# A change to a kernel

A Trainium2 kernel in raw Bass. Each change is traced through the code before it is run; then its result is given, and at the end why.

## The inputs

From the reference program:

~~~python
D_MODEL = 1024
BATCH = 1
SEQ = 512
DEPTH = 2
DEC_BATCH = 1
DEC_SEQ = 64
PAST_LEN = 1024
CHUNK = 64
N_PREV_CHUNKS = 8
N_BAND = N_PREV_CHUNKS + 1
BAND_ROWS = N_PREV_CHUNKS * CHUNK
D_MIX = D_MODEL
HEADS_A = 8
HEAD_DIM_A = 64
WIDTH_A = HEADS_A * HEAD_DIM_A
HEADS_R = 4
HEAD_DIM_R = 128
WIDTH_R = HEADS_R * HEAD_DIM_R
N_PROJ = 3 * WIDTH_A + 4 * WIDTH_R
REL_CLIP = 2 * CHUNK
D_FF = -(-8 * D_MODEL // (3 * 256)) * 256
ROPE_BASE = 10000.0
RMS_EPS = 1e-6
GN_EPS = 1e-5
NEG_INF = -1e30
kernel_name = "hybrid_band_attn_retention_stream_step"
_drawn_inputs = setup_inputs
def setup_inputs(seed: int = 0) -> dict:
    key = jax.random.key(seed)
    ks = jax.random.split(key, 16)
    a_rows = min(BAND_ROWS, PAST_LEN)
    nrm = lambda k, shape, s: jax.random.normal(k, shape, jnp.float32) * s
    return {
        "x_prompt": nrm(ks[0], (BATCH, SEQ, D_MODEL), 1.0),
        "x_sample": nrm(ks[1], (DEC_BATCH, DEC_SEQ, D_MODEL), 1.0),
        "cache_a_k": nrm(ks[2], (DEPTH, DEC_BATCH, a_rows, HEADS_A, HEAD_DIM_A), 1.0),
        "cache_a_v": nrm(ks[3], (DEPTH, DEC_BATCH, a_rows, HEADS_A, HEAD_DIM_A), 1.0),
        "state_ret": nrm(ks[4], (DEPTH, DEC_BATCH, HEADS_R, HEAD_DIM_R, HEAD_DIM_R), 0.5),
        "norm_mix": 1.0 + nrm(ks[5], (DEPTH, D_MODEL), 0.02),
        "w_in": nrm(ks[6], (DEPTH, D_MODEL, N_PROJ), D_MODEL ** -0.5),
        "q_norm": 1.0 + nrm(ks[7], (DEPTH, HEAD_DIM_A), 0.02),
        "k_norm": 1.0 + nrm(ks[8], (DEPTH, HEAD_DIM_A), 0.02),
        "rel_table": nrm(ks[9], (DEPTH, HEADS_A, 2 * REL_CLIP + 1), 0.1),
        "ret_norm": 1.0 + nrm(ks[10], (DEPTH, WIDTH_R), 0.02),
        "w_out": nrm(ks[11], (DEPTH, D_MIX, D_MODEL), D_MIX ** -0.5),
        "norm_ffn": 1.0 + nrm(ks[12], (DEPTH, D_MODEL), 0.02),
        "w_gate": nrm(ks[13], (DEPTH, D_MODEL, D_FF), D_MODEL ** -0.5),
        "w_up": nrm(ks[14], (DEPTH, D_MODEL, D_FF), D_MODEL ** -0.5),
        "w_down": nrm(ks[15], (DEPTH, D_FF, D_MODEL), D_FF ** -0.5),
    }
def setup_inputs(seed=0):
    import zlib
    import numpy as np
    out = dict(_drawn_inputs(seed))
    spreads = {}
    factors = {'q_norm': 8.0,
     'k_norm': 2.693,
     'rel_table': 4.834,
     'ret_norm': 4.476,
     'norm_ffn': 2.759,
     'cache_a_k': 8.0,
     'cache_a_v': 8.0}
    for name, (base, spread) in spreads.items():
        noise = np.random.default_rng([zlib.crc32(name.encode()), seed]).standard_normal(out[name].shape)
        drawn = base * np.exp(spread * noise) if base else spread * noise
        out[name] = __import__('jax').numpy.asarray(drawn.astype(out[name].dtype))
    for name, factor in factors.items():
        out[name] = (out[name] * factor).astype(out[name].dtype)
    return out
~~~

## The kernel

This version passes the check below. Parts that the changes do not touch are left out, as marked.

~~~python
import concourse.bass as bass
from concourse import mybir
from contextlib import ExitStack
F32 = mybir.dt.float32
F32R = mybir.dt.float32r
ALU = mybir.AluOpType
ACT = mybir.ActivationFunctionType
P = 128
DEPTH = 2
D = 1024
KD = D // P
SEQ, DEC, PAST = 512, 64, 1024
TOK = SEQ + DEC
HALF = TOK // 2
QT = SEQ // P
TT = QT + 1
HA, DA = 8, 64
HR, DR = 4, 128
WA, WR = HA * DA, HR * DR
# ... lines 20 to 24 left out
U_IN = (3 * WA + 4 * WR) // P
U_OUT = D // P
U_GROUP = 2 * FT + U_OUT
U_LAYER = U_IN + U_OUT + GROUPS * U_GROUP
RING = 2
STRIP = 5 * P
# ... lines 31 to 35 left out
C_ID = 0
# ... lines 37 to 47 left out
def tok(t):
    return slice(t * P, t * P + rows(t))
def rows(t):
    return P if t < QT else DEC
def backwards(ap, n):
    dims = [list(d) for d in ap.ap]
    step, count = dims[-1]
    assert count == n
    dims[-1] = [-step, n]
    return bass.AP(tensor=ap.tensor, offset=ap.offset + step * (n - 1), ap=dims)
def build(nc, x_prompt, x_sample, cache_k, cache_v, state_in, norm_mix, w_in, q_norm, k_norm, rel_table,
# ... lines 59 to 61 left out
    with ctx:
        ROW = TOK * 4
        base = (nc.sbuf_base + 31) // 32 * 32
        A_X = base
        A_MIX = A_X + KD * ROW
        A_SH = A_MIX + 2 * KD * ROW
# ... lines 68 to 74 left out
        mix = place("mix", [P, KD, 2, TOK], F32R, A_MIX)
        qk = place("qk", [P, 2 * WA // P, TOK], F32, A_SH)
        kc_tok = place("kc_tok", [P, QT, P], F32, A_SH)
        kc_t = place("kc_t", [P, SEQ], F32, A_SH + SEQ * 4)
        vc_tok = place("vc_tok", [P, RING, QT, P], F32, A_SH + 2 * SEQ * 4)
        q_rev = place("q_rev", [P, WA // P, TOK], F32, A_SH + 8 * ROW)
# ... lines 81 to 127 left out
        ps = ctx.enter_context(nc.psum_tensor("ps", [P, 8, 512], F32))
        def sem(name):
            return ctx.enter_context(nc.semaphore(name))
        raw_loaded = [sem(f"raw_loaded{s}") for s in range(RING)]
        hi_done, lo_done, w_used, evacuated = sem("hi_done"), sem("lo_done"), sem("w_used"), sem("evacuated")
# ... lines 133 to 139 stand in the diff
        rms_stat, rms_root, rms_inv, rms_bcast, rms_row = (sem(n) for n in (
            "rms_stat", "rms_root", "rms_inv", "rms_bcast", "rms_row"))
        rope_rows = sem("rope_rows")
        qk_stat, qk_root, qk_inv, qk_bcast, qk_normed = (sem(n) for n in (
            "qk_stat", "qk_root", "qk_inv", "qk_bcast", "qk_normed"))
        ret_ready, tok_ps, tok_evac, g_silu = (sem(n) for n in ("ret_ready", "tok_ps", "tok_evac", "g_silu"))
        ka_out, va_out = sem("ka_out"), sem("va_out")
        strip_loaded = [sem(f"strip_loaded{s}") for s in range(RING)]
        strip_masked = sem("strip_masked")
        kc_loaded = sem("kc_loaded")
        vc_loaded = [sem(f"vc_loaded{s}") for s in range(RING)]
        kct_ps, kct_evac = sem("kct_ps"), sem("kct_evac")
        s_ps, biased, exped, pt_ps, pt_evac, pv_done = (sem(n) for n in (
            "s_ps", "biased", "exped", "pt_ps", "pt_evac", "pv_done"))
        sums_inv, o_normed, ot_ps, ot_out, ot_hi, ot_lo = (sem(n) for n in (
            "sums_inv", "o_normed", "ot_ps", "ot_out", "ot_hi", "ot_lo"))
        dmask_loaded = [sem(f"dmask_loaded{s}") for s in range(RING)]
        state_loaded = sem("state_loaded")
        kd_ps, kd_evac, r_ps, decayed, sv_done, qd_ready = (sem(n) for n in (
            "kd_ps", "kd_evac", "r_ps", "decayed", "sv_done", "qd_ready"))
        bn_parts, bn_done, gn_root, gn_inv, gn_normed, or_ps, or_done, or_hi, or_lo = (sem(n) for n in (
            "bn_parts", "bn_done", "gn_root", "gn_inv", "gn_normed", "or_ps", "or_done", "or_hi", "or_lo"))
        st_ps, st_sum, st_swapped, st_done = (sem(n) for n in ("st_ps", "st_sum", "st_swapped", "st_done"))
        st_stored = [sem(f"st_stored{s}") for s in range(RING)]
        gate_silu, act_f, act_hi, act_lo = (sem(n) for n in ("gate_silu", "act_f", "act_hi", "act_lo"))
        passed = {e.engine: sem(f"passed_{i}") for i, e in enumerate((nc.gpsimd, nc.scalar, nc.vector, nc.tensor))}
        y_ps, y_copied, y_out = sem("y_ps"), sem("y_copied"), sem("y_out")
        block = ctx.enter_context(nc.Block())
        ident = cst[:, C_ID:C_ID + P]
# ... lines 169 to 177 left out
        def wait_apart(eng, *waits):
            for semaphore, count in waits:
                eng.wait_ge(semaphore, count)
            eng.sem_inc(passed[eng.engine], 1)
        FIRST_OUT = U_IN
        FIRST_FFN = U_IN + U_OUT
        DOWN = 2 * FT
        ITEMS_A = [(h, t) for h in range(HA) for t in range(TT)]
        ITEMS_R = [(h, t) for h in range(HR) for t in range(TT)]
        NA, NR = len(ITEMS_A), len(ITEMS_R)
        STEPS_A = NA + 4
        FIRST_HALF = 3 * WA // P
# ... lines 190 to 197 stand in the diff
        def half_bank(i):
            return i % 2 if i < FIRST_R else 6 + i % 2
        @block.sync
        def _(sp):
# ... lines 202 to 206 left out
            def load(slot, n, src, k):
                sp.wait_ge(hi_done, n + 1)
                sp.wait_ge(lo_done, n + 1)
                sp.dma_start(w_raw[:, slot, 0:k, :], src).then_inc(raw_loaded[slot], 16)
            with sp.Fori(0, DEPTH) as l:
# ... lines 212 to 221 left out
                sp.wait_ge(tok_evac, 3 * TT * l + TT)
# ... lines 223 to 247 left out
        def _(pool):
# ... lines 249 to 252 left out
            with pool.Fori(0, DEPTH) as l:
                def load_strip(h):
# ... lines 255 to 257 left out
                    src = bass.AP(tensor=window.tensor, offset=window.offset, ap=[[1, P], [1, STRIP]])
# ... lines 259 to 298 left out
                for h in range(HR):
# ... lines 300 to 302 left out
                    for i, dst in enumerate((ns_prompt, ns_sample)):
                        pool.dma_start(dst[l, 0, h], st_out[:, h % RING, i, :]).then_inc(st_stored[h % RING], 16)
        @block.scalar
        def _(eng):
            def hi(slot, count, n, k):
                eng.wait_ge(raw_loaded[slot], count)
                eng.wait_ge(w_used, n + 1)
                nc.scalar.activation(w_hi[:, slot, 0:k, :], w_raw[:, slot, 0:k, :], ACT.Copy).then_inc(hi_done, 1)
            def norm_in(l, which, dst, k):
                eng.wait_ge(evacuated, x_count(l, which) + k + 1)
                nc.scalar.activation(dst[:, k, 0, :], x[:, k, :], ACT.Copy,
                                     scale=gain[:, which * KD + k:which * KD + k + 1]).then_inc(h_hi, 1)
            def square_in(l, which, sq, k):
                eng.wait_ge(evacuated, x_count(l, which) + k + 1)
# ... lines 317 to 323 left out
            def tok_copy(l, group, dst, t):
                eng.wait_ge(tok_ps, 3 * TT * l + TT * group + t + 1)
                nc.scalar.activation(dst[0:rows(t), t, :], ps[0:rows(t), 4 + t % 4, :], ACT.Copy).then_inc(tok_evac, 1)
            for l in range(DEPTH):
# ... lines 328 to 330 left out
                for i, src in enumerate((q_norm, k_norm)):
                    for half in range(2):
# ... lines 333 to 341 stand in the diff
                unit_hi(0)
                eng.wait_ge(gain_cur, l + 1)
                for k in range(KD):
                    norm_in(l, 0, mix, k)
# ... lines 346 to 353 stand in the diff
                    eng.wait_ge(evacuated, U_LAYER * l + n + EV + 1)
                    nc.scalar.activation(mix_sq[:, n, :], qk[:, n, :], ACT.Square).then_inc(sq_done, 1)
                for n in range(9, 12):
                    unit_hi(n)
# ... lines 358 to 361 left out
                nc.scalar.activation(qk_root_col[:, SEQ:TOK], ps[0:16, 7, 0:DEC], ACT.Sqrt, scale=1.0 / DA,
                                     bias=cst[0:16, C_EPS:C_EPS + 1]).then_inc(qk_root, 1)
                unit_hi(12)
                def half_unit(i):
                    if i % 2 == 0:
                        unit_hi(FIRST_HALF + i // 2 + 1)
                for i in range(PRE):
                    half_unit(i)
                    if i == 0:
                        for t in range(TT):
                            tok_copy(l, 0, va, t)
                for t in range(TT):
# ... lines 374 to 390 stand in the diff
                        continue
                    h, t = ITEMS_A[k]
                    r, w = rows(t), P * (t + 1) if t < QT else TOK
                    if k >= 2 * TT:
                        eng.wait_ge(sums_inv, HA * l + h - 1)
                    eng.wait_ge(biased, NA * l + k + 1)
# ... lines 397 to 402 left out
                def attn_hi(p):
                    eng.wait_ge(w_used, U_LAYER * l + U_IN + RING)
                    eng.wait_ge(ot_out, HA // 2 * l + p + 1)
                    nc.scalar.activation(mix[:, p, 0, :], q_rev[:, p, :], ACT.Copy).then_inc(ot_hi, 1)
                def ret_keys(h):
# ... lines 408 to 410 left out
                    for t in range(TT):
                        bank, c = (0, P * t) if t < QT else (1, 0)
                        last = nc.scalar.activation(kd_tok[0:rows(t), h % 2, t, :], ps[0:rows(t), bank, c:c + P], ACT.Copy,
# ... lines 414 to 420 left out
                def gate_silu_of(h):
                    eng.wait_ge(evacuated, U_LAYER * l + U_IN - HR + h + EV + 1)
                    nc.scalar.activation(gate[:, h, :], gate[:, h, :], ACT.Silu).then_inc(g_silu, 1)
# ... lines 424 to 449 stand in the diff
                    def group_hi(i, s, k=KD):
                        hi(s, 8 * U_LAYER * l + 8 * i + (8 * (FIRST_FFN + U_GROUP * g - s) + 16),
                           U_LAYER * l + i + (FIRST_FFN + U_GROUP * g), k)
                    def silu(f):
                        eng.wait_ge(evacuated, U_LAYER * l + 2 * f + (FIRST_FFN + U_GROUP * g + EV + 1))
                        nc.scalar.activation(work[:, 0, :], work[:, 0, :], ACT.Silu).then_inc(gate_silu, 1)
                    def act_high(f):
                        wait_apart(eng, (act_f, GROUPS * FT * l + f + (FT * g + 1)))
                        nc.scalar.activation(act[:, bass.ds(f, 1), 0, :].rearrange("p a b -> p (a b)"), work[:, 2, :],
                                             ACT.Copy).then_inc(act_hi, 1)
# ... lines 460 to 489 left out
        def _(dve):
# ... lines 491 to 499 left out
            def norm_lo(l, which, dst, k):
                dve.wait_ge(h_hi, 2 * KD * l + which * KD + k + 1)
                nc.vector.scalar_tensor_tensor(dst[:, k, 1, :], x[:, k, :], gain[:, which * KD + k:which * KD + k + 1],
                                               dst[:, k, 0, :].bitcast(F32), ALU.mult, ALU.subtract).then_inc(h_lo, 1)
# ... lines 504 to 512 left out
            def rms_rows(l, which):
                dve.wait_ge(rms_bcast, 2 * l + which + 1)
                nc.vector.tensor_copy(row_f[:, 0:SEQ], ps[:, 7, :])
                nc.vector.tensor_copy(row_f[:, SEQ:TOK], ps[:, 6, P:P + DEC]).then_inc(rms_row, 1)
                dve.wait_ge(rms_row, 2 * l + which + 1)
            dve.sem_inc(lo_done, RING)
            dve.sem_inc(evacuated, RING)
# ... lines 520 to 528 left out
            for k in range(KD):
                b = 4 + 2 * (k % 2)
                if k == KD // 2:
                    dve.wait_ge(gains_ps, 1)
                    nc.vector.tensor_copy(gains[:, 0:DEPTH, :], cols).then_inc(gains_set, 1)
                    dve.wait_ge(gains_set, 1)
                    nc.vector.tensor_scalar(gains[:, 0:DEPTH, 2 * KD], cols[:, :, 2 * KD], -(DA ** -0.5), None,
                                            ALU.mult).then_inc(gains_set, 1)
# ... lines 537 to 544 stand in the diff
                dve.wait_ge(gain_cur, l + 1)
                unit_lo(0)
                for k in range(KD):
                    norm_lo(l, 0, mix, k)
# ... lines 549 to 556 stand in the diff
                unit_lo(3)
                projected(U_LAYER * l + 2)
                nc.vector.tensor_tensor(halves(qk[:, 2, :]), ps[:, 4:6, 0:HALF], halves(row_f[:]), ALU.mult).then_inc(evacuated, 1)
                dve.wait_ge(const_in, 32)
                for dst, table in ((rcos, cos), (rsin, sin)):
                    nc.vector.tensor_tensor(dst[:, 0:SEQ], row_f[:, 0:SEQ], table, ALU.mult)
                    last = nc.vector.tensor_tensor(dst[:, SEQ:TOK], row_f[:, SEQ:TOK], table[:, 0:DEC], ALU.mult)
# ... lines 564 to 572 left out
                def half_unit(i):
                    n, half = FIRST_HALF + i // 2, i % 2
                    c = slice(HALF * half, HALF * half + HALF)
                    bank = ps[:, half_bank(i), 0:HALF]
                    if half == 0:
                        unit_lo(n + 1)
                        dve.wait_ge(half_ps, UNITS_H * l + n - FIRST_HALF + 1)
                    else:
                        projected(U_LAYER * l + n)
                    out = evacuated if half else half_out
                    if n < FIRST_HALF + 8:
                        if i >= 2:
                            dve.wait_ge(ret_ready, 16 * l + i - 1)
                        dst, H = qk_ret[:, n - FIRST_HALF, c], P // 2
                        nc.vector.tensor_tensor(dst, bank, rcos[:, c], ALU.mult)
                        nc.vector.tensor_tensor(vt[0:H, 0, c], bank[H:P, :], rsin[H:P, c], ALU.mult)
                        nc.vector.tensor_tensor(vt[H:P, 0, c], bank[0:H, :], rsin[0:H, c], ALU.mult).then_inc(out, 1)
                        dve.wait_ge(*(out, U_LAYER * l + n + EV + 1) if half else (out, UNITS_H * l + n - FIRST_HALF + 1))
                        nc.vector.tensor_tensor(dst, dst, vt[:, 0, c], ALU.add).then_inc(ret_ready, 1)
                    else:
                        j = n - FIRST_HALF - 8
                        if i == 16 + half:
                            dve.wait_ge(ret_ready, 16 * l + 16)
                        dst = vt[:, j, c] if j < 4 else gate[:, j - 4, c]
                        nc.vector.tensor_tensor(dst, bank, row_f[:, c], ALU.mult).then_inc(out, 1)
                def qk_normalise(i):
# ... lines 599 to 601 left out
                    src = (qk[:, j, 0:SEQ], qk[:, j, SEQ:TOK])
                    if j < 4:
# ... lines 604 to 606 left out
                        dst = backwards(q_rev[:, j, SEQ:TOK], DEC)
                    else:
                        nc.vector.scalar_tensor_tensor(src[0], src[0], g, ps[:, b, :], ALU.mult, ALU.mult)
                        dst = src[1]
# ... lines 611 to 619 left out
                def add_bias(k):
                    h, t = ITEMS_A[k]
                    r, w = rows(t), P * (t + 1) if t < QT else TOK
                    waits = [(s_ps, NA * l + k + 1)]
                    if t == 0:
                        waits.append((strip_masked, HA * l + h + 1))
                    if k >= 3:
                        waits.append((pt_ps, NA * l + k - 2))
                    wait_apart(dve, *waits)
                    if t < QT:
                        src, bias = ps[:, 2 + t % 2, 0:w], strip[:, h % RING, STRIP - w:STRIP]
                        dst = work[:, k % 3, 0:w]
                    else:
                        src, bias = ps[0:r, 2:4, 0:HALF], halves(strip[P - DEC:P, h % RING, 0:TOK])
                        dst = halves(work[0:r, k % 3, :])
                    nc.vector.tensor_tensor_reduce(out=dst, in0=src, in1=bias, scale=1.0, scalar=3e38, op0=ALU.add,
                                                   op1=ALU.min, accum_out=least[0:r, k % 4:k % 4 + 1]).then_inc(biased, 1)
                def probs_out(k):
                    h, t = ITEMS_A[k]
                    dve.wait_ge(pt_ps, NA * l + k + 1)
                    if k >= 2:
                        dve.wait_ge(pv_done, NA * l + k - 1)
# ... lines 642 to 647 left out
                def head_normalise(h):
                    dve.wait_ge(exped, NA * l + TT * (h + 1))
                    nc.vector.reciprocal(rsum[:, h % 2, 0:QT], sums[:, h % 2, 0:QT])
                    nc.vector.reciprocal(rsum[0:DEC, h % 2, QT:TT], sums[0:DEC, h % 2, QT:TT]).then_inc(sums_inv, 1)
                    dve.wait_ge(sums_inv, HA * l + h + 1)
                    dve.wait_ge(pv_done, NA * l + TT * (h + 1))
                    p, c = h // 2, DA * (h % 2)
                    if p >= RING:
                        dve.wait_ge(ot_ps, HA // 2 * l + p - 1)
                    nc.vector.tensor_tensor(o_tok[:, p % 2, 0:QT, c:c + DA],
                                            ps[:, 6 + h % 2, 0:QT * DA].rearrange("p (t d) -> p t d", t=QT),
                                            rsum[:, h % 2, 0:QT].unsqueeze(2).to_broadcast([P, QT, DA]), ALU.mult)
                    nc.vector.tensor_scalar(o_tok[0:DEC, p % 2, QT, c:c + DA], ps[0:DEC, 6 + h % 2, QT * DA:TT * DA],
                                            rsum[0:DEC, h % 2, QT:TT], None, ALU.mult).then_inc(o_normed, 1)
                def attn_lo(p):
# ... lines 663 to 672 stand in the diff
                        probs_out(k - 2)
                def mask_scores(k):
# ... lines 675 to 677 left out
                    dve.wait_ge(r_ps, NR * l + k + 1)
                    if t == 0:
                        dve.wait_ge(dmask_loaded[h % RING], 16 * HR // RING * l + 16 * (h // RING + 1))
                    if k >= 3:
                        dve.wait_ge(sv_done, NR * l + k - 2)
                    nc.vector.tensor_tensor(work[0:r, k % 3, 0:w], ps[0:r, 2 + k % 2, 0:w], dmask[0:r, h % RING, c:c + w],
                                            ALU.mult).then_inc(decayed, 1)
                def query_decay(h):
                    dve.wait_ge(ret_ready, 16 * l + 16)
                    if h >= RING:
                        dve.wait_ge(sv_done, NR * l + TT * (h - RING + 1))
# ... lines 689 to 692 left out
                def group_stats(h):
                    dve.wait_ge(sv_done, NR * l + TT * (h + 1))
# ... lines 695 to 712 left out
                def gated(h):
                    dve.wait_ge(or_ps, HR * l + h + 1)
                    dve.wait_ge(st_ps, HR * l + min(h + 2, HR))
                    dve.wait_ge(g_silu, HR * l + h + 1)
                    g = gain[:, 2 * KD + 2 + h:2 * KD + 3 + h]
                    nc.vector.scalar_tensor_tensor(gate[:, h, 0:SEQ], ps[:, 0, :], g, gate[:, h, 0:SEQ], ALU.mult, ALU.mult)
                    nc.vector.scalar_tensor_tensor(gate[:, h, SEQ:TOK], ps[:, 1, 0:DEC], g, gate[:, h, SEQ:TOK],
                                                   ALU.mult, ALU.mult).then_inc(or_done, 1)
                def gated_lo(h):
                    dve.wait_ge(or_hi, HR * l + h + 1)
                    nc.vector.tensor_tensor(mix[:, 4 + h, 1, :], gate[:, h, :], mix[:, 4 + h, 0, :].bitcast(F32), ALU.subtract).then_inc(or_lo, 1)
                def states(h):
                    H = P // 2
# ... lines 726 to 740 left out
                        last = nc.vector.scalar_tensor_tensor(st_out[:, h % RING, i, :], st_tmp[:, i, :], cst[:, c:c + 1],
                                                              st_swap[:, i, :], ALU.mult, ALU.add)
# ... lines 743 to 774 stand in the diff
                    if c > 1:
                        add_square(l, 1, ffn_sq, c - 1)
# ... lines 777 to 780 left out
                for g in range(GROUPS):
# ... lines 782 to 786 left out
                    def product(f):
                        dve.wait_ge(gate_silu, GROUPS * FT * l + f + (FT * g + 1))
                        dve.wait_ge(evacuated, U_LAYER * l + 2 * f + (first + 1 + EV + 1))
# ... lines 790 to 828 left out
                        group_lo(U_GROUP, 0)
                    add_to_x(U_LAYER * l + first + DOWN + U_OUT - 1, 1, U_OUT - 1)
# ... lines 831 to 836 stand in the diff
                    pe.wait_ge(evacuated, n + EV - 1)
                    bank = 2 * slot
                for k in range(nk):
                    if ready:
# ... lines 841 to 851 stand in the diff
                pe.wait_ge(sq_sum, (KD - 1) * (2 * l + which + 1))
                for t in range(TT):
                    last = nc.tensor.matmul(ps[0:rows(t), 6, t:t + 1], sq[:, 0, tok(t)], cst[:, C_ONE:C_ONE + 1],
                                            start=True, stop=True)
                last.then_inc(rms_stat, 1)
            def rms_spread(l, which):
                pe.wait_ge(rms_inv, 2 * l + which + 1)
                for t in range(TT):
                    r = rows(t)
                    dst = ps[:, 7, tok(t)] if t < QT else ps[:, 6, P:P + DEC]
                    last = nc.tensor.transpose(dst, inv[0:r, t:t + 1].to_broadcast([r, P]), ident[0:r, 0:r])
                last.then_inc(rms_bcast, 1)
            def to_tokens(l, group, tiles):
                for t in range(TT):
                    if t == 4:
                        wait_apart(pe, (tok_evac, 3 * TT * l + TT * group + 1))
# ... lines 868 to 870 left out
            pe.sem_inc(w_used, RING)
            pe.wait_ge(ident_in, 16)
            for k in range(KD):
                b = 4 + 2 * (k % 2)
                if k == KD // 2:
                    pe.wait_ge(gains_in, 16 * 7 * DEPTH)
                    n = DEPTH * GAINS
                    nc.tensor.transpose(ps[:, 0, 0:n], gain_rows, ident[0:n, 0:n]).then_inc(gains_ps, 1)
                if k % (KD // 2) == 0:
# ... lines 880 to 885 stand in the diff
                    last = nc.tensor.transpose(dst, stage[0:r, t, P * k:P * k + P], ident[0:r, 0:r])
# ... lines 887 to 892 stand in the diff
                def mix_ready(k):
                    pe.wait_ge(h_lo, 2 * KD * l + k + 1)
# ... lines 895 to 912 left out
                def half_unit(i):
                    n, half = FIRST_HALF + i // 2, i % 2
                    if half == 0:
                        pe.wait_ge(lo_done, U_LAYER * l + n + RING + 1)
                    if i < 2:
                        pe.wait_ge(evacuated, U_LAYER * l + n - 2 + EV + 1)
                    elif half == 0:
                        pe.wait_ge(half_out, UNITS_H * l + n - FIRST_HALF)
                    else:
                        pe.wait_ge(evacuated, U_LAYER * l + n - 1 + EV + 1)
                    for k in range(KD):
                        for j, (w, part) in enumerate(PASSES):
                            last = nc.tensor.matmul(ps[:, half_bank(i), 0:HALF], w[:, n % 2, k, :],
                                                    mix[:, k, part, HALF * half:HALF * half + HALF],
                                                    start=k == 0 and j == 0, stop=k == KD - 1 and j == 2)
                    last.then_inc(w_used if half else half_ps, 1)
# ... lines 929 to 935 left out
                for i in range(PRE):
                    half_unit(i)
                    if i == 0:
                        pe.wait_ge(evacuated, U_LAYER * l + 11 + EV + 1)
                        pe.wait_ge(qk_root, l + 1)
                        to_tokens(l, 0, vt)
                    elif i <= 4:
                        if i == 1:
                            pe.wait_ge(qk_inv, l + 1)
                            pe.wait_ge(tok_evac, 3 * TT * l + TT)
                        spread_roots(2 * i - 2)
                        spread_roots(2 * i - 1)
                pe.wait_ge(qk_normed, 8 * l + 8)
                to_tokens(l, 1, qk[:, 4:8, :])
# ... lines 950 to 958 stand in the diff
                    hr = head_rows(h)
                    q, keys = q_rev[hr, h // 2, tok(t)], qk[hr, 4 + h // 2, :]
                    waits = []
                    if t in (0, QT) and k:
# ... lines 963 to 972 stand in the diff
                        nc.tensor.matmul(ps[:, 2 + t % 2, 0:P * (t + 1)], q, keys[:, 0:P * (t + 1)],
                                         start=True, stop=True).then_inc(s_ps, 1)
                    else:
                        wait_apart(pe, *waits)
                        cached = kc_t[hr, :]
                        nc.tensor.matmul(ps[0:DEC, 2, 0:HALF], q, cached[:, 0:HALF], start=True, stop=True)
                        nc.tensor.matmul(ps[0:DEC, 3, 0:SEQ - HALF], q, cached[:, HALF:SEQ], start=True, stop=True)
                        nc.tensor.matmul(ps[0:DEC, 3, SEQ - HALF:HALF], q, keys[:, SEQ:TOK],
                                         start=True, stop=True).then_inc(s_ps, 1)
                def probs(k):
                    h, t = ITEMS_A[k]
                    waits = [(exped, NA * l + k + 1)]
                    if k >= 2:
                        waits.append((pt_evac, NA * l + k - 1))
                    wait_apart(pe, *waits)
                    b, src = 4 + k % 2, work[:, k % 3, :]
                    if t < QT:
                        for s in range(t + 1):
                            last = nc.tensor.transpose(ps[:, b, P * s:P * s + P], src[:, P * s:P * s + P], ident)
                    else:
                        idr = ident[0:DEC, 0:DEC]
                        for s in range(QT):
                            nc.tensor.transpose(ps[:, b, DEC * s:DEC * s + DEC], src[0:DEC, P * s:P * s + P], idr)
                        last = nc.tensor.transpose(ps[0:DEC, b, QT * DEC:TT * DEC], src[0:DEC, SEQ:TOK], idr)
                    last.then_inc(pt_ps, 1)
                def values(k):
                    h, t = ITEMS_A[k]
                    b, c, src = 6 + h % 2, DA * h, pt[:, k % 2, :]
# ... lines 1001 to 1006 stand in the diff
                                                    start=s == 0, stop=s == t)
                    else:
                        p = h // 2
                        pe.wait_ge(vc_loaded[p % RING], 16 * (HA // 2 // RING) * l + 16 * (p // RING + 1))
                        vc = vc_tok[:, p % RING, :, :]
                        out = ps[0:DEC, b, QT * DA:TT * DA]
                        for s in range(QT):
                            nc.tensor.matmul(out, src[:, DEC * s:DEC * s + DEC], vc[:, s, DA * (h % 2):DA * (h % 2) + DA],
                                             start=s == 0, stop=False)
                        last = nc.tensor.matmul(out, src[0:DEC, QT * DEC:TT * DEC], va[0:DEC, QT, c:c + DA],
                                                start=False, stop=True)
# ... lines 1018 to 1027 stand in the diff
                for k in range(STEPS_A):
                    if k in AT_A:
                        half_unit(PRE + AT_A.index(k))
                    if k % (2 * TT) == 0 and k < NA:
                        cache_keys(k // (2 * TT))
                    if k < NA:
                        scores(k)
                    if 0 <= k - 2 < NA:
                        probs(k - 2)
                    if 0 <= k - 3 < NA:
                        values(k - 3)
# ... lines 1039 to 1045 stand in the diff
                        pe.wait_ge(or_done, HR * l + h - 1)
                    if h:
                        pe.wait_ge(st_sum, HR * l + h)
                    for t in range(TT):
                        dst = ps[:, 0, tok(t)] if t < QT else ps[0:DEC, 1, 0:P]
                        last = nc.tensor.transpose(dst, qk_ret[:, 4 + h, tok(t)], ident)
                    last.then_inc(kd_ps, 1)
                def ret_scores(k):
                    h, t = ITEMS_R[k]
                    if k >= 2:
                        wait_apart(pe, (decayed, NR * l + k - 1))
# ... lines 1057 to 1064 left out
                def ret_values(k):
                    h, t = ITEMS_R[k]
                    pe.wait_ge(decayed, NR * l + k + 1)
# ... lines 1068 to 1074 left out
                    else:
# ... lines 1076 to 1078 left out
                        else:
                            pe.wait_ge(or_done, HR * l + h)
# ... lines 1081 to 1095 left out
                def ret_out(h):
                    pe.wait_ge(gn_normed, HR * l + h + 1)
                    pe.wait_ge(st_sum, HR * l + h + 1)
                    for t in range(TT):
                        r = rows(t)
                        dst = ps[:, 0, tok(t)] if t < QT else ps[:, 1, 0:DEC]
                        last = nc.tensor.transpose(dst, o_tok[0:r, h % 2, t, :], ident[0:r, 0:r])
                    last.then_inc(or_ps, 1)
                pe.wait_ge(ot_out, HA // 2 * l + HA // 2)
# ... lines 1105 to 1111 stand in the diff
                    if i == 0 and h < HR:
                        ret_keys(h)
                    if k < NR:
                        ret_scores(k)
                    if 0 <= k - 2 < NR:
                        ret_values(k - 2)
                    if i == 4 and h >= 1:
                        ret_out(h - 1)
                    if i == 4 and h < HR:
                        ret_states(h)
                def mixed(k):
                    if k < 4:
                        pe.wait_ge(ot_lo, HA // 2 * l + k + 1)
# ... lines 1125 to 1133 stand in the diff
                        unit(U_LAYER * l + c + (FIRST_OUT + s), s, KD, mix)
                def ffn_ready(k):
                    pe.wait_ge(h_lo, 2 * KD * l + KD + k + 1)
                for g in range(GROUPS):
                    first = FIRST_FFN + U_GROUP * g
                    if g == 0:
                        unit(U_LAYER * l + first, 0, KD, ffn, ffn_ready)
                        rms_sums(l, 1, ffn_sq)
                        unit(U_LAYER * l + first + 1, 1, KD, ffn, midway=lambda: rms_spread(l, 1))
# ... lines 1143 to 1153 left out
            pe.wait_ge(evacuated, DEPTH * U_LAYER + EV)
# ... lines 1155 to 1166 left out
def tables():
    import numpy as np
    half = DR // 2
# ... lines 1170 to 1198 left out
    return c.astype(np.float32), np.repeat(np.eye(16, dtype=np.float32), DA, axis=1), decay.astype(np.float32)
# ... lines 1200 to 1216 left out
~~~

## The check

Each version is built for the chip and then run in the instruction-level simulator with its race detector on. The run must end, and the outputs must be finite and agree with the reference within bounds. A version can fail by a data race, a semaphore race, a deadlock, NaN or inf, wrong values, a read of memory that it has not written, or a refusal by the build. The simulator fills memory that was never written with NaN and refuses most reads of bytes that still belong to an earlier tile.

## Change 1, to the kernel above

~~~diff
--- before.py
+++ after.py
@@ -133,7 +133,7 @@
         ident_in, const_in, gains_in, gains_ps, gains_set, gain_cur = (sem(n) for n in (
             "ident_in", "const_in", "gains_in", "gains_ps", "gains_set", "gain_cur"))
         rel_in, line_made, line_out = sem("rel_in"), sem("line_made"), sem("line_out")
-        x_ps = sem("x_ps")
+        x_ps, x_tail = sem("x_ps"), sem("x_tail")
         x_in = [sem(f"x_in{s}") for s in range(2)]
         h_hi, h_lo, sq_done, sq_sum = sem("h_hi"), sem("h_lo"), sem("sq_done"), sem("sq_sum")
         half_ps, half_out = sem("half_ps"), sem("half_out")
@@ -190,8 +190,8 @@
         UNITS_H = U_IN - FIRST_HALF
         PRE = 6
         STEPS_R = NR + TT
-        AT_A = [k for k in range(NA) if k % 10 in (0, 3, 4, 7)] + [NA, NA + 2]
-        AT_R = [k for k in range(NR - 2) if k % TT in (0, TT - 1) and k > 1 and k < NR - TT + 1] + [NR + 2, NR + 3]
+        AT_A = [k for k in range(NA) if k % TT in (0, TT - 1)] + [NA, NA + 2]
+        AT_R = [k for k in range(1, NR + 1) if k % TT in (0, TT - 1)]
         FIRST_R = PRE + len(AT_A)
         assert FIRST_R + len(AT_R) == 2 * UNITS_H and FIRST_R == 2 * (UNITS_H - HR)
         NORM_ORDER = [j + 4 * i for j in range(4) for i in range(2)]
@@ -333,9 +333,14 @@
                         eng.dma_start(gain_rows[r + 2 * KD + i:r + 2 * KD + i + 1, DA * half:DA * half + DA],
                                        src[l:l + 1, :]).then_inc(gains_in, 16)
                 eng.dma_start(gain_rows[r + 2 * KD + 2:r + GAINS, :], ret_norm[l].rearrange("(k p) -> k p", p=P)).then_inc(gains_in, 16)
+            eng.sem_inc(hi_done, RING)
+            for k in range(KD):
+                eng.wait_ge(x_ps, k + 1)
+                nc.scalar.activation(x[:, k, SEQ:TOK], ps[:, 5 + 2 * (k % 2), 0:DEC], ACT.Copy).then_inc(x_tail, 1)
+            eng.wait_ge(x_tail, KD)
+            eng.wait_ge(raw_loaded[0], 16)
             eng.dma_start(cst[:, P:C_ALL], const[:, P:C_ALL]).then_inc(const_in, 16)
             eng.dma_start(spread[:], spread_in).then_inc(const_in, 16)
-            eng.sem_inc(hi_done, RING)
             with eng.Fori(0, DEPTH) as l:
                 def unit_hi(n, k=KD):
                     hi(n % 2, 16 * (U_LAYER // 2) * l + 16 * (n // 2 + 1), U_LAYER * l + n, k)
@@ -346,8 +351,8 @@
                 unit_hi(1)
                 for k in range(KD):
                     square_in(l, 0, mix_sq, k)
+                unit_hi(2)
                 rms_sqrt(l, 0)
-                unit_hi(2)
                 for n in range(8):
                     if n >= 2:
                         unit_hi(n + 1)
@@ -374,17 +379,17 @@
                     tok_copy(l, 1, vr, t)
                 def cache_keys(p):
                     eng.wait_ge(kct_ps, HA // 2 * l + p + 1)
-                    nc.scalar.activation(kc_t[:], ps[:, 3, :], ACT.Copy).then_inc(kct_evac, 1)
+                    nc.scalar.activation(kc_t[:], ps[:, 6, :], ACT.Copy).then_inc(kct_evac, 1)
                 def attn_out(p):
                     eng.wait_ge(ot_ps, HA // 2 * l + p + 1)
                     nc.scalar.activation(q_rev[:, p, 0:SEQ].rearrange("p (t q) -> p t q", t=QT),
-                                         backwards(ps[:, 2, :].rearrange("p (t q) -> p t q", t=QT), P), ACT.Copy)
-                    nc.scalar.activation(q_rev[:, p, SEQ:TOK], backwards(ps[:, 3, 0:DEC], DEC), ACT.Copy).then_inc(ot_out, 1)
+                                         backwards(ps[:, 7, :].rearrange("p (t q) -> p t q", t=QT), P), ACT.Copy)
+                    nc.scalar.activation(q_rev[:, p, SEQ:TOK], backwards(ps[:, 2, 0:DEC], DEC), ACT.Copy).then_inc(ot_out, 1)
                 for k in range(STEPS_A + 1):
+                    if k >= 14 and (k - 14) % 10 == 0:
+                        attn_out((k - 14) // 10)
                     if k in AT_A:
                         half_unit(PRE + AT_A.index(k))
-                    if k >= 14 and (k - 14) % 10 == 0:
-                        attn_out((k - 14) // 10)
                     if k % 10 == 0 and k < NA:
                         cache_keys(k // 10)
                     if k >= NA:
@@ -424,26 +429,29 @@
                 def ret_hi(h):
                     eng.wait_ge(or_done, HR * l + h + 1)
                     nc.scalar.activation(mix[:, 4 + h, 0, :], gate[:, h, :], ACT.Copy).then_inc(or_hi, 1)
-                for k in range(STEPS_R + 1):
+                for k in range(NR + 3):
                     h, i = k // TT, k % TT
                     if k in AT_R:
                         half_unit(FIRST_R + AT_R.index(k))
                     if i == 0 and h < HR:
                         ret_keys(h)
-                    if i == 1 and 1 <= h < HR:
+                    if i == 1 and h >= 1:
                         gate_silu_of(h - 1)
+                    if i == 1 and h == HR:
+                        for p in range(HA // 2):
+                            attn_hi(p)
                     if i == 2 and h >= 1:
                         group_root(h - 1)
-                gate_silu_of(HR - 1)
-                for p in range(HA // 2):
-                    attn_hi(p)
-                for h in range(HR):
+                for h in range(HR - 1):
                     ret_hi(h)
+                unit_hi(FIRST_OUT + 1)
+                ret_hi(HR - 1)
                 eng.wait_ge(va_out, 32 * l + 32)
                 for s in range(RING):
                     eng.wait_ge(st_stored[s], 2 * 16 * HR // RING * l + 2 * 16 * HR // RING)
                 for c in range(U_OUT):
-                    unit_hi(FIRST_OUT + c + 1)
+                    if c:
+                        unit_hi(FIRST_OUT + c + 1)
                     norm_in(l, 1, ffn, c)
                     square_in(l, 1, ffn_sq, c)
                 for g in range(GROUPS):
@@ -537,8 +545,7 @@
                     dve.wait_ge(gains_set, 2)
                     nc.vector.tensor_copy(gain[:], gains[:, 0, :]).then_inc(gain_cur, 1)
                 dve.wait_ge(x_ps, k + 1)
-                nc.vector.tensor_copy(x[:, k, 0:SEQ], ps[:, b, :])
-                nc.vector.tensor_copy(x[:, k, SEQ:TOK], ps[:, b + 1, 0:DEC]).then_inc(evacuated, 1)
+                nc.vector.tensor_copy(x[:, k, 0:SEQ], ps[:, b, :]).then_inc(evacuated, 1)
             with dve.Fori(0, DEPTH) as l:
                 def unit_lo(n, k=KD):
                     lo(n % 2, U_LAYER * l + n, k)
@@ -549,8 +556,8 @@
                 unit_lo(1)
                 for k in range(1, KD):
                     add_square(l, 0, mix_sq, k)
+                unit_lo(2)
                 rms_invert(l, 0)
-                unit_lo(2)
                 rms_rows(l, 0)
                 for n in range(2):
                     scaled(U_LAYER * l + n, n % 2, qk[:, n, :])
@@ -663,10 +670,10 @@
                     dve.wait_ge(ot_hi, HA // 2 * l + p + 1)
                     nc.vector.tensor_tensor(mix[:, p, 1, :], q_rev[:, p, :], mix[:, p, 0, :].bitcast(F32), ALU.subtract).then_inc(ot_lo, 1)
                 for k in range(STEPS_A):
+                    if k >= 8 and (k - 8) % 5 == 0 and (k - 8) // 5 < HA:
+                        head_normalise((k - 8) // 5)
                     if k in AT_A:
                         half_unit(PRE + AT_A.index(k))
-                    if k >= 8 and (k - 8) % 5 == 0 and (k - 8) // 5 < HA:
-                        head_normalise((k - 8) // 5)
                     if k < NA:
                         add_bias(k)
                     if 0 <= k - 2 < NA:
@@ -743,32 +750,40 @@
                     last.then_inc(st_done, 1)
                 dve.wait_ge(state_loaded, 16 * l + 16)
                 dve.wait_ge(pt_ps, NA * l + NA)
-                for k in range(STEPS_R + 1):
+                for k in range(NR + 4):
                     h, i = k // TT, k % TT
-                    if k in AT_R:
-                        half_unit(FIRST_R + AT_R.index(k))
                     if i == 0 and h >= 2:
                         gated(h - 2)
                     if i == 0 and 1 <= h <= HR:
                         states(h - 1)
+                    if k in AT_R:
+                        half_unit(FIRST_R + AT_R.index(k))
                     if i == 0 and h < HR:
                         query_decay(h)
                     if k < NR:
                         mask_scores(k)
+                    if i == 1 and h == HR:
+                        for p in range(2):
+                            attn_lo(p)
                     if i == 2 and 1 <= h <= HR:
                         group_stats(h - 1)
                     if i == 3 and 1 <= h <= HR:
+                        if h == HR:
+                            attn_lo(2)
                         group_normalise(h - 1)
-                for p in range(HA // 2):
-                    attn_lo(p)
-                for h in range(HR):
+                attn_lo(3)
+                for h in range(HR - 1):
                     gated_lo(h)
+                unit_lo(FIRST_OUT + 1)
+                gated(HR - 1)
+                gated_lo(HR - 1)
                 def add_to_x(n, s, c):
                     projected(n)
                     xc = x[:, bass.ds(c, 1), :].rearrange("p o (a b) -> p (o a) b", a=2)
                     nc.vector.tensor_tensor(xc, dense(s), xc, ALU.add).then_inc(evacuated, 1)
                 for c in range(U_OUT):
-                    unit_lo(FIRST_OUT + c + 1)
+                    if c:
+                        unit_lo(FIRST_OUT + c + 1)
                     add_to_x(U_LAYER * l + FIRST_OUT + c, c % 2 if c else 3, c)
                     if c:
                         norm_lo(l, 1, ffn, c - 1)
@@ -831,6 +846,13 @@
         @block.tensor
         def _(pe):
             PASSES = ((w_hi, 0), (w_hi, 1), (w_lo, 0))
+            def passes(bank, slot, k, nk, src):
+                for i, (w, part) in enumerate(PASSES):
+                    for half in range(2):
+                        last = nc.tensor.matmul(ps[:, bank + half, 0:HALF], w[:, slot, k, :],
+                                                src[:, k, part, HALF * half:HALF * half + HALF],
+                                                start=k == 0 and i == 0, stop=k == nk - 1 and i == 2)
+                return last
             def unit(n, slot, nk, src, ready=None, bank=None, midway=None):
                 pe.wait_ge(lo_done, n + RING + 1)
                 if bank is None:
@@ -841,11 +863,7 @@
                         ready(k)
                     if midway and k == nk // 2:
                         midway()
-                    for i, (w, part) in enumerate(PASSES):
-                        for half in range(2):
-                            last = nc.tensor.matmul(ps[:, bank + half, 0:HALF], w[:, slot, k, :],
-                                                    src[:, k, part, HALF * half:HALF * half + HALF],
-                                                    start=k == 0 and i == 0, stop=k == nk - 1 and i == 2)
+                    last = passes(bank, slot, k, nk, src)
                 last.then_inc(w_used, 1)
             def rms_sums(l, which, sq):
                 pe.wait_ge(const_in, 32)
@@ -880,6 +898,7 @@
                     pe.wait_ge(x_in[k // (KD // 2)], 32)
                 if k >= 2:
                     pe.wait_ge(evacuated, RING + k - 1)
+                    pe.wait_ge(x_tail, k - 1)
                 for t in range(TT):
                     r = rows(t)
                     dst = ps[:, b, tok(t)] if t < QT else ps[:, b + 1, 0:DEC]
@@ -887,6 +906,7 @@
                 last.then_inc(x_ps, 1)
             pe.wait_ge(gains_set, 2)
             pe.wait_ge(evacuated, EV)
+            pe.wait_ge(x_tail, KD)
             with pe.Fori(0, DEPTH) as l:
                 def in_unit(n, slot, ready=None):
                     unit(U_LAYER * l + n, slot, KD, mix, ready)
@@ -950,9 +970,10 @@
                 def cache_keys(p):
                     pe.wait_ge(kc_loaded, 16 * (HA // 2) * l + 16 * (p + 1))
                     if p:
-                        pe.wait_ge(biased, NA * l + 2 * TT * p)
+                        pe.wait_ge(s_ps, NA * l + 2 * TT * p)
+                        pe.wait_ge(o_normed, HA * l + 2 * p - 1)
                     for t in range(QT):
-                        last = nc.tensor.transpose(ps[:, 3, P * t:P * t + P], kc_tok[:, t, :], ident)
+                        last = nc.tensor.transpose(ps[:, 6, P * t:P * t + P], kc_tok[:, t, :], ident)
                     last.then_inc(kct_ps, 1)
                 def scores(k):
                     h, t = ITEMS_A[k]
@@ -963,10 +984,10 @@
                         waits.append((biased, NA * l + k))
                     elif k >= 2:
                         waits.append((biased, NA * l + k - 1))
-                    if t == 1 and h % 2 == 0:
+                    if t == QT and h % 2 == 0:
                         waits.append((kct_evac, HA // 2 * l + h // 2 + 1))
-                    if t == QT and h and h % 2 == 0:
-                        waits.append((ot_out, HA // 2 * l + h // 2))
+                        if h:
+                            waits.append((ot_out, HA // 2 * l + h // 2))
                     if t < QT:
                         for semaphore, count in waits:
                             pe.wait_ge(semaphore, count)
@@ -1001,6 +1022,10 @@
                     pe.wait_ge(pt_evac, NA * l + k + 1)
                     if t == 0 and h >= 2:
                         pe.wait_ge(o_normed, HA * l + h - 1)
+                    if t == 0 and h % 2 == 0:
+                        pe.wait_ge(kct_evac, HA // 2 * l + h // 2 + 1)
+                    if t == 0 and h % 2 and h > 1:
+                        pe.wait_ge(ot_out, HA // 2 * l + h // 2)
                     if t < QT:
                         for s in range(t + 1):
                             last = nc.tensor.matmul(ps[:, b, DA * t:DA * t + DA], src[:, P * s:P * s + P], va[:, s, c:c + DA],
@@ -1018,10 +1043,10 @@
                     last.then_inc(pv_done, 1)
                 def pair_out(p):
                     pe.wait_ge(o_normed, HA * l + 2 * p + 2)
-                    pe.wait_ge(biased, NA * l + min(2 * TT * (p + 1) + QT, NA))
+                    pe.wait_ge(biased, NA * l + min(2 * TT * (p + 1) + QT - 1, NA))
                     for t in range(TT):
                         r = rows(t)
-                        dst = ps[:, 2, tok(t)] if t < QT else ps[:, 3, 0:DEC]
+                        dst = ps[:, 7, tok(t)] if t < QT else ps[:, 2, 0:DEC]
                         last = nc.tensor.transpose(dst, o_tok[0:r, p % 2, t, :], ident[0:r, 0:r])
                     last.then_inc(ot_ps, 1)
                 pe.wait_ge(evacuated, U_LAYER * l + FIRST_HALF + EV)
@@ -1039,7 +1064,7 @@
                     if k >= 13 and (k - 13) % 10 == 0:
                         pair_out((k - 13) // 10)
                 pe.wait_ge(evacuated, U_LAYER * l + U_IN - HR + EV)
-                pe.wait_ge(o_normed, HA * l + HA)
+                pe.wait_ge(ot_out, HA // 2 * l + HA // 2)
                 to_tokens(l, 2, vt)
                 def ret_keys(h):
                     if h >= 2:
@@ -1105,7 +1130,7 @@
                 pe.wait_ge(tok_evac, 3 * TT * l + 3 * TT)
                 pe.wait_ge(ret_ready, 16 * l + 16)
                 pe.wait_ge(state_loaded, 16 * l + 16)
-                for k in range(STEPS_R):
+                for k in range(NR + 2):
                     h, i = k // TT, k % TT
                     if k in AT_R:
                         half_unit(FIRST_R + AT_R.index(k))
@@ -1125,9 +1150,20 @@
                     else:
                         pe.wait_ge(or_lo, HR * l + k - 3)
                 pe.wait_ge(evacuated, U_LAYER * l + U_IN + EV)
-                unit(U_LAYER * l + FIRST_OUT, 0, KD, mix, mixed, bank=6)
-                pe.wait_ge(or_done, HR * l + HR)
-                unit(U_LAYER * l + FIRST_OUT + 1, 1, KD, mix)
+                pe.wait_ge(lo_done, U_LAYER * l + FIRST_OUT + RING + 1)
+                for k in range(KD - 1):
+                    mixed(k)
+                    if k == 4:
+                        ret_out(HR - 1)
+                    passes(6, 0, k, KD, mix)
+                pe.wait_ge(lo_done, U_LAYER * l + FIRST_OUT + RING + 2)
+                pe.wait_ge(decayed, NR * l + NR)
+                for k in range(KD - 1):
+                    passes(2, 1, k, KD, mix)
+                mixed(KD - 1)
+                passes(6, 0, KD - 1, KD, mix).then_inc(w_used, 1)
+                passes(2, 1, KD - 1, KD, mix).then_inc(w_used, 1)
+                wait_apart(pe, (or_done, HR * l + HR))
                 with pe.Fori(1, U_OUT // 2) as c2:
                     c = 2 * c2
                     for s in range(2):
~~~

### Trace

1. The hunks in order.
 - New semaphore x_tail.
 - AT_A and AT_R lists change.
 - Scalar prologue: copies the 64 sample columns from banks 5/7 into x, then waits, then issues the const DMAs. hi_done inc moves ahead.
 - unit_hi(2)/unit_lo(2) move before rms_sqrt/rms_invert.
 - cache_keys moves from bank 3 to 6. attn_out reads bank 7 and bank 2 in place of 2 and 3.
 - Retention loops shorten. attn_hi, attn_lo and gate_silu_of move into them. gated(HR-1) moves after unit_lo(FIRST_OUT+1).
 - Vector prologue drops the tail copy. PE adds passes() and x_tail waits.
 - PE attention waits on s_ps, o_normed, kct_evac and ot_out. The first two output units interleave in banks 6 and 2.

2. Counts. NA = 40 and k % 5 in (0,4) gives 16, plus 40 and 42, so 18. FIRST_R = 24. UNITS_H = 28 − 12 = 16, and 2*(16−4) = 24 holds. NR = 20; k in 1..20 with residues 0 or 4 gives 4,5,9,10,14,15,19,20, which is 8. 24 + 8 = 32 = 2*UNITS_H. The assert holds. PE runs k to 21, Scalar to 22, Vector to 23, so each reaches 20.

3. Prologue. PE at k >= 2 waits evacuated >= RING+k−1 and x_tail >= k−1, so banks b and b+1 are both released by their own readers. Vector reads bank b (4 or 6), Scalar reads 5 or 7: no shared bank. Does x's tail reach later readers? Scalar waits x_tail >= KD itself. Vector reads x[:,k,:] in norm_lo after h_hi, which a Scalar instruction increments after that wait, so the tail is ordered. add_square reads squares, made by Scalar. Scalar reads x head after evacuated. Does the gain_rows transpose in bank 0 matter? It is untouched.

4. Could the prologue deadlock? Scalar waits raw_loaded[0] >= 16 before issuing const DMAs. SP's first load waits hi_done >= n+1 and lo_done >= n+1; hi_done has been incremented by RING before this wait and lo_done by Vector at its start. The SP prologue lines are left out, but nothing printed makes weight loading need const_in. Vector waits const_in only in rcos/rsin, after the loop begins, and PE in rms_sums. raw_loaded[0] could jump past 16? The second slot-0 load needs hi_done >= 3, produced only by Scalar later, so 16 is stable.

5. unit_hi(2) before rms_sqrt: it needs w_used >= 3, that is unit 0 finished by PE, and raw slot 0 loaded after hi and lo of unit 0. PE computes unit 0, then sums after the squares; unit 0 needs h_lo, from norm_lo before. Vector unit_lo(2) needs hi of 2, issued after the squares. PE's order puts unit 0 before the sums as in the FFN form. If unit 1 carries rms_spread midway, unit 1 needs rms_inv, which follows unit_lo(2), needing unit 0 only. No cycle.

6. Cache keys in bank 6. Before p = 0, bank 6 was not used by half units PRE: i < 6 uses i%2, banks 0/1, since FIRST_R = 24. Bank 6 before that: rms row and to_tokens banks 4..7. Scalar's tok_copy for group 1 reads bank 6; does PE wait for it? The lines after to_tokens(l,1) before the loop are partly left out, and qk normalise banks also. PE's own prior waits inside to_tokens cover only one tile. Values(0) writes bank 6 in the old code at k=3, after exped from Scalar, hence after tok_copy. Now cache_keys(0) comes at k=0 after scores' predecessors: half_unit(6) at k = 0 comes first on PE, since 0 is in AT_A.

7. Does half_unit(6) order tok_copy group 1? i=6 is half 0 of n=15, waiting lo_done >= U_LAYER*l+18, which is the increment for unit 15 (RING + 15 + 1). Vector's lo of unit 15 needs Scalar's hi of 15. Scalar issues unit_hi(FIRST_HALF+i//2+1): i=4 gives 15, before tok_copy(l,1,vr,t). So this does not order it. The wait half_out >= UNITS_H*l+3 comes from half 4's evacuation on Vector, also not ordering. half_unit order: on PE `if half == 0` only these.

8. Therefore the closing line has to be `pe.wait_ge(evacuated, U_LAYER * l + FIRST_HALF + EV)` or the omitted line after pair_out. Evacuated at that level says unit 11 done, not tok_copy. The diff's context shows that line followed by the hidden 1052–1058 region: line 1027 is the wait, and `for k in range(STEPS_A)` is line 1028 on. Line 1027 being the last of the hidden 1018–1027 block, nothing else can lie between them.9. One other increment remains on that path: `pe.wait_ge(kc_loaded, ...)` precedes the transposes. kc_tok at A_SH overlays qk tile 0, so its load follows the q consumption. Its issuing lines fall in the left-out DMA code; SP's printed `sp.wait_ge(tok_evac, 3 * TT * l + TT)` covers group 0 only. Whether the issue also follows group 1's evacuation is not printed. Scalar's read of bank 6 (tile t=2) stays open there.

10. Bank 6 for p >= 1. At k = 10, s_ps >= 10 closes kc_t's last read (head 1, t=4), and o_normed >= 1 says head 0 was read out. values(10) at k = 13 waits kct_evac >= 2. Last trip: k = 30 waits o_normed >= 5 (head 4). Vector issues head_normalise(4) at its k = 28. Closed.

11. Bank 7. pair_out(0) at k = 13 waits o_normed >= 2; the next bank-7 values, head 3, wait ot_out >= 1. For the tail in bank 2, biased >= 13 covers item 12, its last user; item 13 sits in bank 3. scores(14) waits ot_out >= 1. The last pair waits biased >= 40, and ot_out >= 4 guards to_tokens(l,2). Scalar calls attn_out before half_unit at k = 14, and Vector normalises head 1 before its k = 13 bias, so no cycle appears.

12. Retention. Vector k = 5 runs states(0), then half_unit(25). PE k = 5 runs half_unit, then ret_keys(1), which waits st_sum >= 1. At k = 10, gated(0) needs or_ps >= 1 and st_ps >= 2, both issued by PE at k = 9. At k = 21 Scalar needs unit 27 evacuated; Vector did it at k = 20. attn_hi waits all 28 units used before overwriting mix.

13. Output units. unit_hi(28) is issued at i = 30, k = 19. PE waits its lo, then evacuated >= U_IN+EV for banks 6/7. ret_out(3) at k = 4 waits gn_normed and st_sum, four each, and or_lo >= 1 comes from gated_lo(0), issued earlier. Unit 29's hi and lo precede ret_hi(3) and gated(3), so no cycle. Banks 2/3 wait decayed >= 20. The accumulation groups lie in banks 6,7,2,3 while ret_out touches 0,1, so `first_mm` clearing, which the Trainium skill's PSUM page limits to the written bank, harms none. Both w_used increments come in order; c = 0 skips unit 29's second conversion and c = 1 takes unit 30.

14. Forecast: every printed count agrees. The riskiest new access is cache_keys(0) writing bank 6 after tok_copy's read, hinging on the unseen kc_loaded issue; for later pairs o_normed closes it. No printed line proves a failure, so a pass is the likelier outcome, with a PSUM data race as the main alternative.

Verdict before the run: it passes the check (chance of passing: 60 in 100).

### Result

The version failed with a data race.

~~~text
PsumBankConflict: PSUM bank conflict (core 0): PE WRITE(ps) and the earlier Activation READ(ps) both use PSUM bank 6, partitions 0-31, and nothing orders them: the earlier instruction is Activation instruction #76 and engine PE is only synchronized with Activation instructions through #74.
Prior Instruction I-780 : ACT Activation wait:S[tok_ps]>=R[Activation_tmp_777] out=[dt.float32@vr_59_set+1024:[[2560, 128], [1, 512]]] in=[dt.float32@ps_set+3072:[[4096, 128], [1, 512]], 0, 1, 0] func=ActivationFunctionType.Copy  update:S[tok_evac]++1
Current Instruction I-4186 :  PE Matmult wait:S[kc_loaded]>=R[PE_tmp_4183] out=[dt.float32@ps_set+3072:[[4096, 128], [1, 128]]] in=[dt.float32@cst_set:[[1563, 128], [1, 128]], dt.float32@kc_tok_52_set:[[512, 128], [1, 128]]] start_tensor_calc=True stop_tensor_calc=True is_transpose=True tile_size=(128, 128) tile_position=(0, 0) 
~~~

## Trying a fix

Step 9 left this open: Activation #76 is `tok_copy(l, 1, vr, 2)` reading bank 6, I-4186 is `cache_keys(0)`, and PE is synchronized only through #74. The repair supplies a `tok_evac` wait for p = 0; later pairs already have `o_normed`.

~~~diff
--- before.py
+++ after.py
@@ -973,4 +973,6 @@
                         pe.wait_ge(s_ps, NA * l + 2 * TT * p)
                         pe.wait_ge(o_normed, HA * l + 2 * p - 1)
+                    else:
+                        pe.wait_ge(tok_evac, 3 * TT * l + 2 * TT)
                     for t in range(QT):
                         last = nc.tensor.transpose(ps[:, 6, P * t:P * t + P], kc_tok[:, t, :], ident)
~~~

The count 2 * TT covers all five copies of group 1, so the bank 6 read ends before the first transpose. Scalar issues those copies before its own attention loop, and they need only the group 1 transposes that PE issued earlier, so no cycle arises. Group 2 increments follow a later PE `to_tokens`, hence after this wait. The remaining risk is a second fault in the attention or retention reordering that stopped showing behind this one. Chance of passing: 77 in 100.

The patched version passed the check.

The run confirms that the `tok_evac` wait closes the bank 6 race and the check reports no second fault behind it; the patched version was not run on a chip. The patch cures the fault. For bank 6 alone `3 * TT * l + TT + 3` would do, so `2 * TT` also waits for the copies of t = 3 and t = 4, which read banks 7 and 4.

## Why change 1 failed

The deciding rule comes from the message and from the Trainium skill's PSUM page: two engines in one bank and quadrant need a semaphore. Before the change, `values(0)` was the first attention write to bank 6, behind the `exped` wait of `probs(0)`, which follows all the copies in Scalar's queue. On a chip (not run) an overlap would raise `PSUM_COLLISION` and corrupt data.

The trace in hindsight. Steps 6 to 9 reached the exact pair, and step 7 rightly showed that `half_unit(6)` does not order it. Step 6 wrongly called the lines between PE's `to_tokens(l, 1, qk[:, 4:8, :])` and the attention loop partly left out: all of them stand in the kernel or in the diff, and the only statement among them outside the function definitions is the `evacuated` wait. Step 8 then looked for "the closing line" in `pe.wait_ge(evacuated, U_LAYER * l + FIRST_HALF + EV)` and found that it counts only unit evacuations. It also spoke of a hidden region after that line, then contradicted itself: the loop follows directly.

Step 9 left the order to the issue of the `kc_tok` load, and step 14 turned that open question into "No printed line proves a failure". The forecast of a pass thus leaned, without evidence, on `kc_loaded` carrying the order of group 1. On the printed lines nothing did: before `cache_keys(0)`, PE's only wait on a group 1 copy is `3 * TT * l + TT * group + 1`, which covers t = 0 alone, and SP's printed wait stops at group 0. With no ordering line printed, and only an assumption about left-out lines to supply one, a race was the better forecast.

The orders that steps 10 and 11 give for banks 6 and 7 hold. Two slips decide nothing: step 13 reverses two waits, since PE waits `evacuated` before `lo_done` there, and step 1 moves all of `attn_lo` into the loop, while `attn_lo(3)` stays after it.

To carry over. When a PSUM write moves to another bank, find the last access to that bank on every other engine and the exact semaphore count PE has waited for by then. The wait may be on that access's own semaphore or on one raised by a later compute instruction of the same engine, as `exped` was before the change. A count that covers only the first of several copies, or a wait that comes later in PE's queue, does not by itself protect the new write.
